# A change to a kernel

A Trainium2 kernel in raw Bass. Each change is traced through the code before it is run; then its result is given, and at the end why.

## The inputs

From the reference program:

~~~python
D_MODEL = 1024
BATCH = 1
SEQ = 256
DEPTH = 2
MIX_WIDTH = D_MODEL
ATT_WIDTH = MIX_WIDTH // 2
FOURIER_WIDTH = MIX_WIDTH - ATT_WIDTH
N_HEADS = 8
HEAD_DIM = ATT_WIDTH // (2 * N_HEADS)
V_HEAD_DIM = 2 * HEAD_DIM
N_FGROUPS = 4
FGROUP_DIM = FOURIER_WIDTH // N_FGROUPS
IN_COLS = 3 * ATT_WIDTH + FOURIER_WIDTH
D_FF = ((8 * D_MODEL + 3 * 256 - 1) // (3 * 256)) * 256
Q_BLOCK = 128
LN_EPS = 1e-5
SUBLN_EPS = 1e-5
ALPHA = (2.0 * DEPTH) ** 0.25
BETA = (8.0 * DEPTH) ** -0.25
LAMBDA_STD = 0.1
DEPTH_2 = 1
N_ATTN_HEADS = 8
HEAD_DIM_2 = 64
ATTN_WIDTH = N_ATTN_HEADS * HEAD_DIM_2
N_CONV_GROUPS = 8
CONV_GROUP_DIM = 64
CONV_WIDTH = N_CONV_GROUPS * CONV_GROUP_DIM
CONV_KSIZE = 3
D_FF_2 = 2816
N_SUBLAYERS = 3
N_MOD = 3
EPS = 1e-6
FFN_RES_WEIGHT = 0.5
MIX_IN_WIDTH = 3 * CONV_WIDTH + 3 * ATTN_WIDTH + 2 * D_MODEL
_drawn_inputs = setup_inputs
def setup_inputs(seed=0):
    out = dict(first_inputs(seed))
    for name, value in second_inputs(seed + 1).items():
        if name != "x":
            out[name + "_2"] = value
    return out
def setup_inputs(seed=0):
    import zlib
    import numpy as np
    out = dict(_drawn_inputs(seed))
    spreads = {}
    factors = {'ln_in_g': 4.515,
     'ln_in_b': 3.253,
     'lam_params': 4.548,
     'subln_g': 8.0,
     'b_f': 8.0,
     'ln1_g': 3.511,
     'ln1_b': 3.409,
     'ln2_g': 3.604,
     'ln2_b': 3.498,
     'norm1_g_2': 8.0,
     'norm2_g_2': 7.262,
     'b_merge_2': 8.0,
     'norm3_g_2': 64.0,
     'final_g_2': 7.961,
     'w_attn_out_2': 3.144}
    for name, (base, spread) in spreads.items():
        noise = np.random.default_rng([zlib.crc32(name.encode()), seed]).standard_normal(out[name].shape)
        drawn = base * np.exp(spread * noise) if base else spread * noise
        out[name] = __import__('jax').numpy.asarray(drawn.astype(out[name].dtype))
    for name, factor in factors.items():
        out[name] = (out[name] * factor).astype(out[name].dtype)
    return out
~~~

## The kernel

This version passes the check below. Parts that the changes do not touch are left out, as marked.

~~~python
import math
from contextlib import ExitStack
import numpy as np
import concourse.bass as bass
from concourse import mybir
F32 = mybir.dt.float32
F32R = mybir.dt.float32r
BF16 = mybir.dt.bfloat16
ALU = mybir.AluOpType
ACT = mybir.ActivationFunctionType
AX_X = mybir.AxisListType.X
P = 128
S = 256
D = 1024
KT = D // P
DEPTH = 2
HEADS = 8
ATT = 512
HD = 32
VD = 64
GROUPS = 4
FF = 2816
FT = FF // (2 * P)
SLOTS = 3
CH = 2048
LAYER_CHUNKS = 8 + 4 + 3 * FT
MIX_CHUNKS = 20 + 2 + 2 + 4
N_CHUNKS = DEPTH * LAYER_CHUNKS + 2 * 3 * FT + MIX_CHUNKS
ADA_TILES = 18
ADA_STEPS = ADA_TILES // DEPTH
ALPHA = (2.0 * DEPTH) ** 0.25
LN_EPS = 1e-5
SUBLN_EPS = 1e-5
RMS_EPS = 1e-6
LN1_G, LN1_B, LN2_G, LN2_B, B_F, SUBLN, ONE_MINUS_LI, LAM_INIT, LAM_ROWS = 0, 8, 16, 24, 32, 36, 37, 38, 39
LAYER_COLS = LAM_ROWS + 4 * HD
LNI_G, LNI_B, C_COL, B_ADA, NORM_G, B_MERGE, CONV_W, FINAL_G = 0, 8, 16, 24, 96, 120, 136, 148
COMMON_COLS = FINAL_G + 8
IDENT, ONES_D, TRI, ONES, MASK, DFT_S, DFT_C = 0, 128, 256, 384, 512, 896, 1920
CONST_COLS = DFT_C + 256
DIST, SLOPES = 0, 512
CONST16_COLS = SLOPES + HEADS * P
V0, V1, Q0, K0, Q1, K1, U0, U1, O0, G0 = 0, 1, 2, 3, 4, 5, 6, 7, 8, 12
def fused_blocks(nc, xT, stream, ada, w_f, layer_params, common_params, consts32, consts16, outT):
    with ExitStack() as ctx:
        def sb(name, shape, dt=F32):
            return ctx.enter_context(nc.sbuf_tensor(name, shape, dt))
        def sem(name):
            return ctx.enter_context(nc.semaphore(name))
# ... lines 50 to 53 left out
        x_hi = sb("x_hi", [P, KT, S], F32R)
        x_lo = sb("x_lo", [P, KT, S], F32R)
# ... lines 56 to 59 left out
        wf = sb("wf", [P, GROUPS, P])
        lp = sb("lp", [P, LAYER_COLS])
# ... lines 62 to 75 left out
        def view(n, **dims):
            at = used[0]
            used[0] += n
            assert used[0] <= 14720
            return work[:, at:at + n]
# ... lines 81 to 95 left out
        ada_raw = view(KT * 512).rearrange("p (k n) -> p k n", k=KT)
# ... lines 97 to 122 left out
        B = [ctx.enter_context(nc.psum_tensor(f"bank{i}", [P, 512], F32)) for i in range(8)]
        STATS = B[7]
        RES = [B[4], B[5], B[2], B[3]]
# ... lines 126 to 132 left out
        params_landed = sem("params_landed")
        wf_landed = sem("wf_landed")
        ada_landed = sem("ada_landed")
        ada_step = sem("ada_step")
        ada_reduced = sem("ada_reduced")
        ada_kept = sem("ada_kept")
# ... lines 139 to 153 left out
        full_ready = sem("full_ready")
        x_ready = sem("x_ready")
        silu_done = sem("silu_done")
        hidden_ready = sem("hidden_ready")
        hid_hi_ready = sem("hid_hi_ready")
        hid_ready = sem("hid_ready")
# ... lines 160 to 166 left out
        a_ready = sem("a_ready")
        aT_done = sem("aT_done")
        aT_ready = sem("aT_ready")
        o_done = sem("o_done")
# ... lines 171 to 180 left out
        P_ready = sem("P_ready")
        f_done = sem("f_done")
        f_ready = sem("f_ready")
        y_done = sem("y_done")
        mix_f_hi = sem("mix_f_hi")
        mix_f_ready = sem("mix_f_ready")
# ... lines 187 to 210 left out
        def chunk(tiles, slot, kt):
            return tiles[slot][:, :].rearrange("p (k n) -> p k n", k=kt)
        def landed(t, j):
            return 16 * (t + (j // SLOTS + 1))
        MIX_T = (DEPTH * LAYER_CHUNKS + 3 * FT) // SLOTS
        FFN1_T = DEPTH * LAYER_CHUNKS // SLOTS
        assert LAYER_CHUNKS % SLOTS == 0 and (3 * FT) % SLOTS == 0
        LT = LAYER_CHUNKS // SLOTS
        block = ctx.enter_context(nc.Block())
        @block.sync
        def _(sp):
            sp.dma_start(c32[:, :], consts32).then_inc(consts_landed, 16)
            sp.dma_start(state[:, :, 0, :], xT.rearrange("(k p) n -> p k n", p=P)).then_inc(x_landed, 16)
            for s in range(SLOTS):
                sp.dma_start(raw[s][:, :], stream[s]).then_inc(raw_landed[s], 16)
            with sp.Fori(1, N_CHUNKS // SLOTS) as t:
                for s in range(SLOTS):
                    sp.wait_ge(lo_ready, 3 * t + (s - 2))
                    sp.dma_start(raw[s][:, :], stream[bass.ds(3 * t + s, 1)].rearrange("a p n -> (a p) n"))\
                      .then_inc(raw_landed[s], 16)
            for c in range(N_CHUNKS // SLOTS * SLOTS, N_CHUNKS):
                sp.wait_ge(lo_ready, c - 2)
                sp.dma_start(raw[c % SLOTS][:, :], stream[c]).then_inc(raw_landed[c % SLOTS], 16)
            for j in range(4):
                sp.wait_ge(out_ready, 2 * j + 2)
                sp.dma_start(outT[2 * j * P:(2 * j + 2) * P, :].rearrange("(k p) n -> p k n", p=P),
                             state[:, 2 * j:2 * j + 2, 1, :]).then_inc(stored, 16)
            sp.wait_ge(stored, 64)
        @block.gpsimd
        def _(pool):
            pool.dma_start(cp[:, :], common_params).then_inc(common_landed, 16)
            pool.dma_start(c16[:, :], consts16).then_inc(common_landed, 16)
            with pool.Fori(0, DEPTH) as l:
                pool.wait_ge(full_ready, 16 * l + 8)
                pool.wait_ge(x_ready, 16 * l + 8)
                pool.dma_start(lp[:, :], layer_params[bass.ds(l, 1)].rearrange("a p n -> (a p) n"))\
                    .then_inc(params_landed, 16)
                pool.dma_start(wf[:, :, :], w_f[bass.ds(l, 1)].rearrange("a g c d -> c (a g) d"))\
                    .then_inc(wf_landed, 16)
                with pool.Fori(0, ADA_STEPS) as i:
                    pool.wait_ge(ada_step, KT * ADA_STEPS * l + KT * i)
                    pool.dma_start(ada_raw, ada[bass.ds(ADA_STEPS * l + i, 1)].rearrange("a p k n -> (a p) k n"))\
                        .then_inc(ada_landed, 16)
        @block.tensor
        def _(pe):
            def passes(out, wh, wl, xh, xl, natural, start, stop):
                if natural:
                    pairs = ((xh, wh), (xh, wl), (xl, wh))
                else:
                    pairs = ((wh, xh), (wh, xl), (wl, xh))
                for i, (stationary, moving) in enumerate(pairs):
                    last = nc.tensor.matmul(out, stationary, moving, start=start and i == 0,
                                            stop=stop and i == 2, skip_group_check=True)
                return last
            def projection(t, j, bank, xh, xl, ks=range(KT), order=tuple(range(KT)), natural=False, before=None):
                if ks[0] == 0:
                    pe.wait_ge(lo_ready, 3 * t + (j + 1))
                wh, wl = chunk(w_hi, j % SLOTS, KT), chunk(w_lo, j % SLOTS, KT)
                for i in ks:
                    k = order[i]
                    if before is not None:
                        before(k)
                    for n in range(2):
                        cols = slice(n * P, (n + 1) * P)
                        if natural:
                            last = passes(bank[:, n * S:(n + 1) * S], wh[:, k, :], wl[:, k, :], xh[:, k, cols],
                                          xl[:, k, cols], True, i == 0 and n == 0, i == KT - 1)
                        else:
                            last = passes(bank[:, n * S:(n + 1) * S], wh[:, k, cols], wl[:, k, cols], xh[:, k, :],
                                          xl[:, k, :], False, i == 0 and n == 0, i == KT - 1)
                if ks[-1] == KT - 1:
                    last.then_inc(chunk_done, 1)
            def input_tile(n):
                return lambda k: pe.wait_ge(x_ready, 8 * n + (k + 1))
            def stats(n, j, rms):
                pe.wait_ge(squares_done, 4 * n + (j + 1))
                for k in (2 * j, 2 * j + 1):
                    if rms:
                        last = nc.tensor.matmul(STATS[:, S:2 * S], ones_over_d, state[:, k, 1, :],
                                                start=k == 0, stop=k == KT - 1, skip_group_check=True)
                    else:
                        last = nc.tensor.matmul(STATS[:, :], ones_over_d,
                                                state[:, k, :, :].rearrange("p a n -> p (a n)"),
                                                start=k == 0, stop=k == KT - 1, skip_group_check=True)
                if j == 3:
                    last.then_inc(stats_done, 1)
            def ffn_down(t, j, step, first=False, last_step=False, n_out=None, rms=False):
                pe.wait_ge(lo_ready, 3 * t + (j + 1))
                pe.wait_ge(hid_ready, step + 1)
                wh, wl = chunk(w_hi, j % SLOTS, 2), chunk(w_lo, j % SLOTS, 2)
                for n in range(KT):
                    cols = slice(n * P, (n + 1) * P)
                    for k in range(2):
                        last = passes(RES[n // 2][:, (n % 2) * S:(n % 2 + 1) * S], wh[:, k, cols], wl[:, k, cols],
                                      hid_hi[:, k, :], hid_lo[:, k, :], False, first and k == 0 and n % 2 == 0,
                                      last_step and k == 1)
                    if last_step and n % 2 == 1 and n < KT - 1:
                        last.then_inc(down_bank, 1)
                        if n > 1:
                            stats(n_out, n // 2 - 1, rms)
                last.then_inc(chunk_done, 1)
                if last_step:
                    stats(n_out, 2, rms)
                    stats(n_out, 3, rms)
            def ffn(t, j, f, n_in, n_out, rms, with_ada):
                def gate_up(t, j, i, before=None):
                    pe.wait_ge(silu_done, FT * f + i)
                    projection(t, j, B[0], x_hi, x_lo, before=before)
                    pe.wait_ge(hidden_ready, FT * f + i)
                    projection(t, j + 1, B[1], x_hi, x_lo)
                gate_up(t, j, 0, before=input_tile(n_in))
                gate_up(t, j + 2, 1)
                ffn_down(t, j + 4, FT * f, first=True)
                with pe.Fori(0, FT - 2) as i:
                    gate_up(t + i, j + 5, i + 2)
                    ffn_down(t + i, j + 7, FT * f + i + 1)
                    if with_ada:
                        pe.wait_ge(ada_step, KT * ADA_STEPS * f + KT * i + KT)
                        pe.wait_ge(ada_kept, ADA_STEPS * f + i)
                        for q in range(4):
                            last = nc.tensor.matmul(B[6][:, q:q + 1], ada_acc[:, q * P:(q + 1) * P], ones[:, 0:1],
                                                    start=True, stop=True, skip_group_check=True)
                        last.then_inc(ada_reduced, 1)
                ffn_down(t, j + 3 * FT - 1, FT * f + (FT - 1), last_step=True, n_out=n_out, rms=rms)
            pe.wait_ge(consts_landed, 16)
            pe.wait_ge(common_landed, 32)
            for j in range(4):
                stats(0, j, False)
            with pe.Fori(0, DEPTH) as l:
# ... lines 340 to 354 left out
                def transpose_a(h):
                    if h >= 1:
                        pe.wait_ge(aT_ready, 8 * l + h)
                    for m in range(2):
                        pe.wait_ge(a_ready, 16 * l + (2 * h + m + 1))
                        for kk in range(2):
                            last = nc.tensor.transpose(B[6][:, kk * S + m * P:kk * S + (m + 1) * P],
                                                       a_s[:, m, kk * P:(kk + 1) * P], ident)
                    last.then_inc(aT_done, 1)
                def values(h):
                    pe.wait_ge(aT_ready, 8 * l + (h + 1))
                    for m in range(2):
                        for kk in range(2):
                            last = nc.tensor.matmul(B[4 + m][:, h * VD:(h + 1) * VD], aT_s[:, kk, m * P:(m + 1) * P],
                                                    v_s[:, kk, h * VD:(h + 1) * VD], start=kk == 0, stop=kk == 1,
                                                    skip_group_check=True)
                    last.then_inc(o_done, 1)
                def fourier_tokens(g):
                    pe.wait_ge(P_ready, 4 * l + g)
                    for m in range(2):
                        last = nc.tensor.matmul(B[7][:, :], u_s[:, m, g * P:(g + 1) * P], dft_s[:, m, :],
                                                start=m == 0, stop=m == 1)
                    last.then_inc(P_done, 1)
                def fourier_features(g):
                    pe.wait_ge(P_ready, 4 * l + (g + 1))
                    pe.wait_ge(f_ready, 4 * l + g)
                    nc.tensor.matmul(B[0][:, 0:S], cos_c, P_s[:, 0:S], start=True, stop=False)
                    nc.tensor.matmul(B[0][:, 0:S], neg_sin_c, P_s[:, S:2 * S], start=False, stop=True)\
                        .then_inc(f_done, 1)
                def fourier_weights(g):
                    pe.wait_ge(f_ready, 4 * l + (g + 1))
                    pe.wait_ge(mix_f_ready, 4 * l + g)
                    nc.tensor.matmul(B[1][:, 0:S], wf[:, g, :], f_s, start=True, stop=True).then_inc(y_done, 1)
                def transpose_o(m):
                    pe.wait_ge(on_ready, 2 * l + (m + 1))
                    for e in range(4):
                        last = nc.tensor.transpose(B[2 + m][:, e * P:(e + 1) * P], on_s[:, m, e * P:(e + 1) * P],
                                                   ident)
                    last.then_inc(onT_done, 1)
                projection(t, V0, B[0], x_hi, x_lo, natural=True,
                           before=lambda k: pe.wait_ge(x_ready, 16 * l + (k + 1)))
                projection(t, V1, B[1], x_hi, x_lo, natural=True)
                for j in (Q0, K0):
                    pe.wait_ge(proj_evac, 8 * l + (j - 1))
# ... lines 399 to 423 left out
                fourier_features(1)
                pe.wait_ge(wf_landed, 16 * l + 16)
                fourier_weights(0)
                fourier_tokens(3)
# ... lines 428 to 434 left out
                def mixed_tile(k):
                    if k >= 4:
                        pe.wait_ge(mix_f_ready, 4 * l + (k - 3))
                    else:
                        pe.wait_ge(mix_a_ready, 2 * l + 2)
# ... lines 440 to 450 left out
            EV = 8 * DEPTH
            def z_scores(h):
                if h >= 2:
                    pe.wait_ge(z_read, h - 1)
                r = VD * (h % 2)
                q, k = qT[r:r + VD, h // 2, :], kT[r:r + VD, h // 2, :]
                bank = B[2 + h % 2]
                nc.tensor.matmul(bank[:, 0:S], k[:, 0:P], q, start=True, stop=True, skip_group_check=True)
                nc.tensor.matmul(bank[:, S:S + P], k[:, P:S], q[:, P:S], start=False, stop=True,
                                 skip_group_check=True).then_inc(z_done, 1)
            def remainders(h):
                pe.wait_ge(masked_ready, h + 1)
                if h >= 2:
                    pe.wait_ge(log_a_ready, h - 1)
                bank, sp_ = B[4 + h % 2], soft[:, h % 2, :]
                nc.tensor.matmul(bank[:, 0:S], tri, sp_[:, 0:S], start=True, stop=False, skip_group_check=True)
                nc.tensor.matmul(bank[:, P:S], ones, sp_[:, S:S + P], start=False, stop=True, skip_group_check=True)
                nc.tensor.matmul(bank[:, S:S + P], tri, sp_[:, S:S + P], start=False, stop=True,
                                 skip_group_check=True).then_inc(rem_done, 1)
            def values2(h):
                pe.wait_ge(a2_ready, h + 1)
                if h % 2 == 0 and h >= 4:
                    pe.wait_ge(o2_ready, h // 2 - 1)
                r = VD * (h % 2)
                out = B[6 + h // 2 % 2][r:r + VD, :]
                nc.tensor.matmul(out[:, 0:S], v_s[:, 0, h * VD:(h + 1) * VD], log_a[:, h % 2, 0:S], start=True,
                                 stop=False, skip_group_check=True)
                nc.tensor.matmul(out[:, P:S], v_s[:, 1, h * VD:(h + 1) * VD], log_a[:, h % 2, S:S + P], start=False,
                                 stop=True, skip_group_check=True).then_inc(o2_done, 1)
# ... lines 480 to 500 left out
            def out_projection(j, banks, xh, xl, first_tile, ready):
                pe.wait_ge(lo_ready, 3 * t + (j + 1))
                wh, wl = chunk(w_hi, (j) % SLOTS, 4), chunk(w_lo, (j) % SLOTS, 4)
                for k in range(4):
                    ready(k)
                    for n in range(4):
                        cols = slice(n * P, (n + 1) * P)
                        last = passes(banks[n // 2][:, (n % 2) * S:(n % 2 + 1) * S], wh[:, k, cols], wl[:, k, cols],
                                      xh[:, first_tile + k, :], xl[:, first_tile + k, :], False,
                                      k == 0 and n % 2 == 0, k == 3)
                last.then_inc(chunk_done, 1)
# ... lines 512 to 517 left out
            for j in range(4):
                projection(t, 24 + j, RES[j], x_hi, x_lo,
                           before=(lambda k: pe.wait_ge(merged_ready, k // 2 + 1)) if j == 0 else None)
                if j >= 1:
                    stats(7, j - 1, True)
# ... lines 523 to 525 left out
        def _(act):
            def split(t, j, first=False):
                act.wait_ge(raw_landed[j % SLOTS], landed(t, j))
                if not first:
                    act.wait_ge(chunk_done, 3 * t + (j - 2))
                nc.scalar.activation(w_hi[j % SLOTS][:, :], raw[j % SLOTS][:, :], ACT.Copy).then_inc(hi_ready, 1)
            def squares(n, j, ready):
                ready(j)
                nc.scalar.activation(state[:, 2 * j:2 * j + 2, 1, :], state[:, 2 * j:2 * j + 2, 0, :], ACT.Square)\
                    .then_inc(squares_done, 1)
            def after_residual(m):
                return lambda j: act.wait_ge(resid_done, 4 * m + (j + 1))
            def norm(n, shift, full):
                act.wait_ge(var_ready, n + 1)
                nc.scalar.activation(rstd[:, :], var[:, :], ACT.Sqrt).then_inc(std_ready, 1)
                for k in range(KT):
                    act.wait_ge(scaled, 8 * n + (k + 1))
                    nc.scalar.activation(x_hi[:, k, :], state[:, k, 1, :], ACT.Identity, bias=shift(k))\
                        .then_inc(x_hi_ready, 1)
                    if full:
                        nc.scalar.activation(state[:, k, 0, :], state[:, k, 1, :], ACT.Identity, bias=shift(k))\
                            .then_inc(full_ready, 1)
            def ffn(t, j, f, final=False):
                def after_gate(t, j, step):
                    act.wait_ge(chunk_done, 3 * t + (j + 1))
                    act.wait_ge(hidden_ready, step)
                    nc.scalar.activation(gate_act, B[0][:, :], ACT.Silu).then_inc(silu_done, 1)
                def hidden_hi(step):
                    act.wait_ge(hidden_ready, step + 1)
                    nc.scalar.activation(hid_hi[:, :, :].rearrange("p k n -> p (k n)"), hidden, ACT.Copy)\
                        .then_inc(hid_hi_ready, 1)
                def step(t, j, n, last=False):
                    after_gate(t, j, n)
                    split(t, j + 3)
                    if not last:
                        split(t, j + 4)
                    act.wait_ge(chunk_done, 3 * t + (j + 3))
                    hidden_hi(n)
                    if not last:
                        split(t, j + 5)
                after_gate(t, j, FT * f)
                split(t, j + 3)
                split(t, j + 4)
                hidden_hi(FT * f)
                after_gate(t, j + 2, FT * f + 1)
                split(t, j + 5)
                split(t, j + 6)
                act.wait_ge(chunk_done, 3 * t + (j + 5))
                hidden_hi(FT * f + 1)
                split(t, j + 7)
                with act.Fori(0, FT - 2 - (1 if final else 0)) as i:
                    step(t + i, j + 5, FT * f + i + 2)
                if final:
                    step(t + (FT - 3), j + 5, FT * f + (FT - 1), last=True)
# ... lines 580 to 587 left out
            with act.Fori(0, DEPTH) as l:
                t = LT * l
                def evacuate(j):
                    act.wait_ge(chunk_done, 3 * t + (j + 1))
                    bank = B[j % 2][:, :].rearrange("p (m n) -> p m n", m=2)
                    half = 0 if j in (V0, U0, Q0, K0) else 1
                    if j in (V0, V1, U0, U1):
                        out = (v_s if j in (V0, V1) else u_s)[:, :, half * S:(half + 1) * S]
                    else:
                        out = (qT if j in (Q0, Q1) else kT)[:, 2 * half:2 * half + 2, :]
                    scale = HD ** -0.5 if j in (Q0, Q1) else 1.0
                    nc.scalar.activation(out, bank, ACT.Copy, scale=scale).then_inc(proj_evac, 1)
                    split(t, j + 3)
                def exps(h):
                    act.wait_ge(a_ready, 16 * l + 2 * h)
                    for c in range(2):
                        act.wait_ge(neg_max_ready, 16 * l + (2 * h + c + 1))
                        for m in range(2):
                            last = nc.scalar.activation(probs[:, m, c, :], B[2 + c][:, m * S:(m + 1) * S], ACT.Exp,
                                                        bias=neg_max[:, c, m:m + 1],
                                                        accum_out=sums[:, m, c:c + 1])
                        last.then_inc(probs_ready, 1)
                def keep_P(g):
                    act.wait_ge(P_done, 4 * l + (g + 1))
                    act.wait_ge(f_done, 4 * l + g)
                    nc.scalar.activation(P_s, B[7][:, :], ACT.Copy).then_inc(P_ready, 1)
                def mix_fourier(g):
                    act.wait_ge(y_done, 4 * l + (g + 1))
                    nc.scalar.activation(mix_hi[:, 4 + g, :], B[1][:, 0:S], ACT.Identity,
                                         bias=lp[:, B_F + g:B_F + g + 1]).then_inc(mix_f_hi, 1)
                for j in (V0, V1, Q0, K0):
                    evacuate(j)
                act.wait_ge(lam_step, 2 * l + 2)
                nc.scalar.activation(lam_exp, lam_sum, ACT.Exp).then_inc(lam_exp_ready, 1)
                for s in range(9):
                    if s >= 1:
                        exps(s - 1)
                    if s < 8 and s % 2 == 1:
                        evacuate(Q1 + s // 2)
                keep_P(0)
                keep_P(1)
                act.wait_ge(o_done, 8 * l + 8)
                for m in range(2):
                    last = nc.scalar.activation(on_s[:, m, :], B[4 + m][:, :], ACT.Square)
# ... lines 632 to 654 left out
                split(t, LAYER_CHUNKS + 2)
            act.wait_ge(x_ready, 8 * 5)
            act.wait_ge(full_ready, 8 * 5)
            for j in range(4):
                squares(5, j, lambda j: None)
# ... lines 660 to 678 left out
            def log1p_exp(h):
                act.wait_ge(z_done, h + 1)
                if h >= 2:
                    act.wait_ge(z_read, h - 1)
                buf = remain[:, h % 2, :]
                nc.scalar.activation(buf, B[2 + h % 2][:, 0:384], ACT.Abs).then_inc(soft_step, 1)
                act.wait_ge(soft_step, 3 * h + 1)
                nc.scalar.activation(buf, buf, ACT.Exp, scale=-1.0).then_inc(soft_step, 1)
                act.wait_ge(soft_step, 3 * h + 2)
                nc.scalar.activation(buf, buf, ACT.Ln, bias=1.0).then_inc(soft_step, 1)
            def exp_a(h):
                act.wait_ge(log_a_ready, h + 1)
                nc.scalar.activation(log_a[:, h % 2, :], log_a[:, h % 2, :], ACT.Exp).then_inc(a_exp_ready, 1)
            def heads_hi(p):
                act.wait_ge(o2_done, 2 * p + 2)
                nc.scalar.activation(mix_hi[:, p, :], B[6 + p % 2][:, 0:S], ACT.Copy).then_inc(o2_hi, 1)
            def conv_round(n):
                act.wait_ge(conv_step, 4 * n + 4)
                nc.scalar.activation(mix_hi[:, 4 + n, :], conv_y[:, n, :], ACT.Copy).then_inc(conv_hi, 1)
# ... lines 698 to 745 left out
        def _(dve):
            def split(t, j):
                dve.wait_ge(hi_ready, 3 * t + (j + 1))
                nc.vector.tensor_tensor(w_lo[j % SLOTS][:, :], raw[j % SLOTS][:, :],
                                        w_hi[j % SLOTS][:, :].bitcast(F32), ALU.subtract).then_inc(lo_ready, 1)
            def norm_stats(n, eps, rms):
                dve.wait_ge(stats_done, n + 1)
                if rms:
                    nc.vector.tensor_scalar(var[:, :], STATS[:, S:2 * S], eps, None, ALU.add).then_inc(var_ready, 1)
                else:
                    nc.vector.tensor_copy(mean[:, :], STATS[:, 0:S]).then_inc(mean_ready, 1)
# ... lines 757 to 763 left out
            def norm(n, gain, shift, rms):
                norm_stats(n, RMS_EPS if rms else LN_EPS, rms)
                def center(k):
                    nc.vector.tensor_tensor(state[:, k, 1, :], state[:, k, 0, :], mean[:, :], ALU.subtract)\
                        .then_inc(centered, 1)
                if not rms:
                    center(0)
                    center(1)
                dve.wait_ge(std_ready, n + 1)
                nc.vector.reciprocal(rstd[:, :], rstd[:, :]).then_inc(rstd_ready, 1)
                dve.wait_ge(rstd_ready, n + 1)
                for k in range(KT + 1):
                    if k < KT:
                        if not rms:
                            dve.wait_ge(centered, 8 * n + (k + 1))
                        nc.vector.scalar_tensor_tensor(state[:, k, 1, :], state[:, k, 0 if rms else 1, :], gain(k),
                                                       rstd[:, :], ALU.mult, ALU.mult).then_inc(scaled, 1)
                        if not rms and k + 2 < KT:
                            center(k + 2)
                    if k >= 1:
                        dve.wait_ge(x_hi_ready, 8 * n + k)
                        nc.vector.scalar_tensor_tensor(x_lo[:, k - 1, :], state[:, k - 1, 1, :], shift(k - 1),
                                                       x_hi[:, k - 1, :].bitcast(F32), ALU.add, ALU.subtract)\
                            .then_inc(x_ready, 1)
            def residual(j, add, ready):
                ready(j)
# ... lines 790 to 795 left out
                    for m in range(2):
                        k = 2 * j + m
                        last = nc.vector.scalar_tensor_tensor(state[:, k, 0, :], bank[:, m, :], gates[:, add, k:k + 1],
                                                              state[:, k, 0, :], ALU.mult, ALU.add)
                last.then_inc(resid_done, 1)
            def ffn(t, j, f, with_ada, final=False):
                def after_up(t, j, n):
                    dve.wait_ge(chunk_done, 3 * t + (j + 2))
                    dve.wait_ge(silu_done, n + 1)
                    dve.wait_ge(hid_ready, n)
                    nc.vector.tensor_tensor(hidden, gate_act, B[1][:, :], ALU.mult).then_inc(hidden_ready, 1)
                def hidden_lo(n):
                    dve.wait_ge(hidden_ready, n + 1)
                    dve.wait_ge(hid_hi_ready, n + 1)
                    nc.vector.tensor_tensor(hid_lo[:, :, :].rearrange("p k n -> p (k n)"), hidden,
                                            hid_hi[:, :, :].rearrange("p k n -> p (k n)").bitcast(F32), ALU.subtract)\
                        .then_inc(hid_ready, 1)
                def ada_tile(i):
                    a = ADA_STEPS * f + i
                    dve.wait_ge(ada_landed, 16 * a + 16)
                    nc.vector.tensor_scalar(ada_acc[:, :], ada_raw[:, 0, :], c_act[:, 0:1], None, ALU.mult)\
                        .then_inc(ada_step, 1)
                    for k in range(1, KT):
                        dve.wait_ge(ada_step, KT * a + k)
                        nc.vector.scalar_tensor_tensor(ada_acc[:, :], ada_raw[:, k, :], c_act[:, k:k + 1],
                                                       ada_acc[:, :], ALU.mult, ALU.add).then_inc(ada_step, 1)
                def ada_keep(i):
                    a = ADA_STEPS * f + i
                    dve.wait_ge(ada_reduced, a + 1)
                    nc.vector.tensor_copy(mods[:, bass.ds(4 * a, 4)], B[6][:, 0:4]).then_inc(ada_kept, 1)
                def step(t, j, n, i, last=False):
                    split(t, j + 3)
                    if with_ada:
                        ada_tile(i)
                    after_up(t, j, n)
                    if not last:
                        split(t, j + 4)
                    dve.wait_ge(chunk_done, 3 * t + (j + 3))
                    hidden_lo(n)
                    if not last:
                        split(t, j + 5)
                    if with_ada:
                        ada_keep(i)
                split(t, j + 3)
                after_up(t, j, FT * f)
                split(t, j + 4)
                hidden_lo(FT * f)
                split(t, j + 5)
                after_up(t, j + 2, FT * f + 1)
                split(t, j + 6)
                dve.wait_ge(chunk_done, 3 * t + (j + 5))
                hidden_lo(FT * f + 1)
                split(t, j + 7)
                with dve.Fori(0, FT - 2 - (1 if final else 0)) as i:
                    step(t + i, j + 5, FT * f + i + 2, i)
                if final:
                    step(t + (FT - 3), j + 5, FT * f + (FT - 1), None, last=True)
            def after_down(t, j, f):
                return lambda b: (dve.wait_ge(down_bank, 3 * f + (b + 1)) if b < 3
                                  else dve.wait_ge(chunk_done, 3 * t + (j + 1)))
# ... lines 856 to 858 left out
            dve.wait_ge(x_landed, 16)
            for j in range(SLOTS):
                split(0, j)
            norm(0, lambda k: cp[:, LNI_G + k:LNI_G + k + 1], lambda k: cp[:, LNI_B + k:LNI_B + k + 1], False)
            with dve.Fori(0, DEPTH) as l:
                t = LT * l
                dve.wait_ge(params_landed, 16 * l + 16)
                rows = lp[:, LAM_ROWS:LAM_ROWS + 4 * HD]
                nc.vector.tensor_tensor(lam_prod[:, :], rows[:, 0:2 * HD], rows[:, 2 * HD:4 * HD], ALU.mult)\
                    .then_inc(lam_step, 1)
                dve.wait_ge(lam_step, 2 * l + 1)
                nc.vector.reduce_sum(lam_sum, lam_prod[:, :].rearrange("p (a n) -> p a n", a=2), AX_X)\
                    .then_inc(lam_step, 1)
                nc.vector.tensor_scalar(subg, lp[:, SUBLN:SUBLN + 1], lp[:, ONE_MINUS_LI:ONE_MINUS_LI + 1], None,
                                        ALU.mult)
                def unit_max(h, c):
                    dve.wait_ge(scores_done, 16 * l + (2 * h + c + 1))
                    nc.vector.reduce_max(row_max[:, c, :], B[2 + c][:, :].rearrange("p (m n) -> p m n", m=2), AX_X)\
                        .then_inc(row_max_done, 1)
                def unit_neg(h, c):
                    dve.wait_ge(row_max_done, 16 * l + (2 * h + c + 1))
                    nc.vector.tensor_scalar(neg_max[:, c, :], row_max[:, c, :], -1.0, None, ALU.mult)\
                        .then_inc(neg_max_ready, 1)
                def unit_combine(h, m):
                    u = 16 * l + (2 * h + m)
                    dve.wait_ge(probs_ready, 16 * l + (2 * h + 2))
                    nc.vector.reciprocal(inv_sums[:, m, :], sums[:, m, :]).then_inc(inv_ready, 1)
                    dve.wait_ge(inv_ready, u + 1)
                    nc.vector.tensor_scalar(probs[:, m, 1, :], probs[:, m, 1, :], inv_sums[:, m, 1:2], lam, ALU.mult,
                                            ALU.mult).then_inc(second_ready, 1)
                    dve.wait_ge(second_ready, u + 1)
                    if h >= 1:
                        dve.wait_ge(aT_done, 8 * l + h)
                    nc.vector.scalar_tensor_tensor(a_s[:, m, :], probs[:, m, 0, :], inv_sums[:, m, 0:1],
                                                   probs[:, m, 1, :], ALU.mult, ALU.subtract).then_inc(a_ready, 1)
                def keep_aT(h):
                    dve.wait_ge(aT_done, 8 * l + (h + 1))
                    dve.wait_ge(o_done, 8 * l + h)
                    nc.vector.tensor_copy(aT_s[:, :, :].rearrange("p k n -> p (k n)"), B[6][:, :])\
                        .then_inc(aT_ready, 1)
                def keep_f(g):
                    dve.wait_ge(f_done, 4 * l + (g + 1))
                    dve.wait_ge(y_done, 4 * l + g)
                    nc.vector.tensor_copy(f_s, B[0][:, 0:S]).then_inc(f_ready, 1)
                def mix_fourier(g):
                    dve.wait_ge(mix_f_hi, 4 * l + (g + 1))
                    nc.vector.scalar_tensor_tensor(mix_lo[:, 4 + g, :], B[1][:, 0:S], lp[:, B_F + g:B_F + g + 1],
                                                   mix_hi[:, 4 + g, :].bitcast(F32), ALU.add, ALU.subtract)\
                        .then_inc(mix_f_ready, 1)
                for j in (V0, V1, Q0, K0):
                    split(t, j + 3)
                dve.wait_ge(lam_exp_ready, l + 1)
                nc.vector.tensor_scalar(lam, lam_exp[:, 0:1], lam_exp[:, 1:2], lp[:, LAM_INIT:LAM_INIT + 1],
                                        ALU.subtract, ALU.add)
                for s in range(9):
                    if s >= 1:
# ... lines 915 to 948 left out
                for m in range(2):
                    dve.wait_ge(mix_a_hi, 2 * l + (m + 1))
                    out = mix_lo[:, 0:4, m * P:(m + 1) * P]
                    nc.vector.scalar_tensor_tensor(out, B[2 + m][:, :].rearrange("p (e n) -> p e n", e=4), subg,
                                                   mix_hi[:, 0:4, m * P:(m + 1) * P].bitcast(F32), ALU.mult,
                                                   ALU.subtract).then_inc(mix_a_ready, 1)
                dve.wait_ge(full_ready, 16 * l + 8)
                for j in range(4):
                    residual(j, None, lambda j: dve.wait_ge(chunk_done, 3 * t + (O0 + j + 1)))
                    if j < 3:
                        split(t, O0 + j + 3)
# ... lines 960 to 962 left out
                ffn(t, G0, l, True)
                dve.wait_ge(full_ready, 16 * l + 16)
                for j in range(4):
                    residual(j, None, after_down(t, LAYER_CHUNKS - 1, l))
                norm(2 * l + 2, lambda k: lp[:, LN2_G + k:LN2_G + k + 1], lambda k: lp[:, LN2_B + k:LN2_B + k + 1],
                     False)
                split(t, LAYER_CHUNKS + 2)
            dve.wait_ge(ada_kept, ADA_TILES)
            nc.vector.tensor_tensor(mods[:, :], mods[:, :], cp[:, B_ADA:B_ADA + 72], ALU.add).then_inc(mods_step, 1)
            dve.wait_ge(mods_step, 1)
# ... lines 973 to 981 left out
            def modulated_norm(n, i):
                norm(n, lambda k: gains[:, i, k:k + 1], lambda k: mods[:, 24 * i + k:24 * i + k + 1], True)
            dve.wait_ge(full_ready, 8 * 5)
            modulated_norm(5, 0)
            ffn(FFN1_T, 0, 2, False)
# ... lines 987 to 1008 left out
            def subtract_remainder(h):
                dve.wait_ge(rem_done, h + 1)
                dve.wait_ge(z_read, h + 1)
                nc.vector.tensor_tensor(log_a[:, h % 2, :], log_a[:, h % 2, :], B[4 + h % 2][:, 0:384],
                                        ALU.subtract).then_inc(log_a_ready, 1)
            def mask_a(h):
                dve.wait_ge(a_exp_ready, h + 1)
                nc.vector.tensor_tensor(log_a[:, h % 2, :], log_a[:, h % 2, :], mask, ALU.mult).then_inc(a2_ready, 1)
            def heads_lo(p):
                dve.wait_ge(o2_hi, p + 1)
                nc.vector.tensor_tensor(mix_lo[:, p, :], B[6 + p % 2][:, 0:S], mix_hi[:, p, :].bitcast(F32),
                                        ALU.subtract).then_inc(o2_ready, 1)
            def conv(i):
                dve.wait_ge(chunk_done, 3 * t + 11 + i)
                dve.wait_ge(proj_evac, 8 * DEPTH + 10)
                nc.vector.tensor_tensor(vpad[:, 2 * i:2 * i + 2, 2:S + 2],
                                        B[i][:, :].rearrange("p (m n) -> p m n", m=2), gate_c[:, 2 * i:2 * i + 2, :],
# ... lines 1026 to 1028 left out
                for n in (2 * i, 2 * i + 1):
                    y = conv_y[:, n, :]
                    tap = [cp[:, CONV_W + 4 * w + n:CONV_W + 4 * w + n + 1] for w in range(3)]
                    nc.vector.tensor_scalar(y, vpad[:, n, 0:S], tap[0], None, ALU.mult).then_inc(conv_step, 1)
                    for w in (1, 2):
                        dve.wait_ge(conv_step, 4 * n + w)
# ... lines 1035 to 1058 left out
            for j, banks in ((20, B[2:4]), (21, B[4:6])):
                dve.wait_ge(chunk_done, 3 * t + j + 1)
                dve.wait_ge(proj_evac, 8 * DEPTH + 18)
                for q in range(2):
                    p = 2 * (j - 20) + q
# ... lines 1064 to 1105 left out
def _tiles(w, kt, cols):
    k, n = w.shape
    a = w.reshape(k // (kt * P), kt, P, n // cols, cols)
    return a.transpose(0, 3, 2, 1, 4).reshape(-1, P, kt * cols)
def _ffn_chunks(w_gu, w_down):
    gate, up, down = _tiles(w_gu[:, :FF], KT, 256), _tiles(w_gu[:, FF:], KT, 256), _tiles(w_down, 2, D)
    order = [gate[0], up[0], gate[1], up[1], down[0]]
    for i in range(2, FT):
        order += [gate[i], up[i], down[i - 1]]
    return order + [down[FT - 1]]
def _columns(v):
    return np.asarray(v).reshape(-1, P).T
# ... lines 1118 to 1141 left out
def kernel(**inputs):
# ... lines 1143 to 1162 left out
    layer_params = np.zeros((DEPTH, P, LAYER_COLS), np.float32)
# ... lines 1164 to 1190 left out
    ins = [nc.dram_tensor(k, v.shape, mybir.dt.from_np(v.dtype), kind="ExternalInput").ap() for k, v in arrays.items()]
    outT = nc.dram_tensor("outT", (D, S), F32, kind="ExternalOutput").ap()
# ... lines 1193 to 1196 left out
~~~

## The check

Each version is built for the chip and then run in the instruction-level simulator with its race detector on. The run must end, and the outputs must be finite and agree with the reference within bounds. A version can fail by a data race, a semaphore race, a deadlock, NaN or inf, wrong values, a read of memory that it has not written, or a refusal by the build. The simulator fills memory that was never written with NaN and refuses most reads of bytes that still belong to an earlier tile.

## Change 1, to the kernel above

~~~diff
--- before.py
+++ after.py
@@ -240,17 +240,10 @@
         def _(pool):
             pool.dma_start(cp[:, :], common_params).then_inc(common_landed, 16)
             pool.dma_start(c16[:, :], consts16).then_inc(common_landed, 16)
-            with pool.Fori(0, DEPTH) as l:
-                pool.wait_ge(full_ready, 16 * l + 8)
-                pool.wait_ge(x_ready, 16 * l + 8)
-                pool.dma_start(lp[:, :], layer_params[bass.ds(l, 1)].rearrange("a p n -> (a p) n"))\
-                    .then_inc(params_landed, 16)
-                pool.dma_start(wf[:, :, :], w_f[bass.ds(l, 1)].rearrange("a g c d -> c (a g) d"))\
-                    .then_inc(wf_landed, 16)
-                with pool.Fori(0, ADA_STEPS) as i:
-                    pool.wait_ge(ada_step, KT * ADA_STEPS * l + KT * i)
-                    pool.dma_start(ada_raw, ada[bass.ds(ADA_STEPS * l + i, 1)].rearrange("a p k n -> (a p) k n"))\
-                        .then_inc(ada_landed, 16)
+            pool.dma_start(ada_raw, ada[0]).then_inc(ada_landed, 16)
+            with pool.Fori(1, ADA_TILES) as a:
+                pool.wait_ge(ada_step, KT * a)
+                pool.dma_start(ada_raw, ada[bass.ds(a, 1)].rearrange("a p k n -> (a p) k n")).then_inc(ada_landed, 16)
         @block.tensor
         def _(pe):
             def passes(out, wh, wl, xh, xl, natural, start, stop):
@@ -313,12 +306,13 @@
                     stats(n_out, 2, rms)
                     stats(n_out, 3, rms)
             def ffn(t, j, f, n_in, n_out, rms, with_ada):
-                def gate_up(t, j, i, before=None):
+                def gate_up(t, j, i):
                     pe.wait_ge(silu_done, FT * f + i)
-                    projection(t, j, B[0], x_hi, x_lo, before=before)
+                    projection(t, j, B[0], x_hi, x_lo)
                     pe.wait_ge(hidden_ready, FT * f + i)
                     projection(t, j + 1, B[1], x_hi, x_lo)
-                gate_up(t, j, 0, before=input_tile(n_in))
+                projection(t, j, B[0], x_hi, x_lo, before=input_tile(n_in))
+                projection(t, j + 1, B[1], x_hi, x_lo)
                 gate_up(t, j + 2, 1)
                 ffn_down(t, j + 4, FT * f, first=True)
                 with pe.Fori(0, FT - 2) as i:
@@ -326,7 +320,6 @@
                     ffn_down(t + i, j + 7, FT * f + i + 1)
                     if with_ada:
                         pe.wait_ge(ada_step, KT * ADA_STEPS * f + KT * i + KT)
-                        pe.wait_ge(ada_kept, ADA_STEPS * f + i)
                         for q in range(4):
                             last = nc.tensor.matmul(B[6][:, q:q + 1], ada_acc[:, q * P:(q + 1) * P], ones[:, 0:1],
                                                     start=True, stop=True, skip_group_check=True)
@@ -370,20 +363,23 @@
                                                     skip_group_check=True)
                     last.then_inc(o_done, 1)
                 def fourier_tokens(g):
-                    pe.wait_ge(P_ready, 4 * l + g)
+                    if g >= 1:
+                        pe.wait_ge(P_ready, 4 * l + g)
                     for m in range(2):
                         last = nc.tensor.matmul(B[7][:, :], u_s[:, m, g * P:(g + 1) * P], dft_s[:, m, :],
                                                 start=m == 0, stop=m == 1)
                     last.then_inc(P_done, 1)
                 def fourier_features(g):
                     pe.wait_ge(P_ready, 4 * l + (g + 1))
-                    pe.wait_ge(f_ready, 4 * l + g)
+                    if g >= 1:
+                        pe.wait_ge(f_ready, 4 * l + g)
                     nc.tensor.matmul(B[0][:, 0:S], cos_c, P_s[:, 0:S], start=True, stop=False)
                     nc.tensor.matmul(B[0][:, 0:S], neg_sin_c, P_s[:, S:2 * S], start=False, stop=True)\
                         .then_inc(f_done, 1)
                 def fourier_weights(g):
                     pe.wait_ge(f_ready, 4 * l + (g + 1))
-                    pe.wait_ge(mix_f_ready, 4 * l + g)
+                    if g >= 1:
+                        pe.wait_ge(mix_f_ready, 4 * l + g)
                     nc.tensor.matmul(B[1][:, 0:S], wf[:, g, :], f_s, start=True, stop=True).then_inc(y_done, 1)
                 def transpose_o(m):
                     pe.wait_ge(on_ready, 2 * l + (m + 1))
@@ -546,9 +542,10 @@
                         nc.scalar.activation(state[:, k, 0, :], state[:, k, 1, :], ACT.Identity, bias=shift(k))\
                             .then_inc(full_ready, 1)
             def ffn(t, j, f, final=False):
-                def after_gate(t, j, step):
+                def after_gate(t, j, step, first=False):
                     act.wait_ge(chunk_done, 3 * t + (j + 1))
-                    act.wait_ge(hidden_ready, step)
+                    if not first:
+                        act.wait_ge(hidden_ready, step)
                     nc.scalar.activation(gate_act, B[0][:, :], ACT.Silu).then_inc(silu_done, 1)
                 def hidden_hi(step):
                     act.wait_ge(hidden_ready, step + 1)
@@ -563,7 +560,7 @@
                     hidden_hi(n)
                     if not last:
                         split(t, j + 5)
-                after_gate(t, j, FT * f)
+                after_gate(t, j, FT * f, first=True)
                 split(t, j + 3)
                 split(t, j + 4)
                 hidden_hi(FT * f)
@@ -599,7 +596,8 @@
                     nc.scalar.activation(out, bank, ACT.Copy, scale=scale).then_inc(proj_evac, 1)
                     split(t, j + 3)
                 def exps(h):
-                    act.wait_ge(a_ready, 16 * l + 2 * h)
+                    if h >= 1:
+                        act.wait_ge(a_ready, 16 * l + 2 * h)
                     for c in range(2):
                         act.wait_ge(neg_max_ready, 16 * l + (2 * h + c + 1))
                         for m in range(2):
@@ -609,14 +607,21 @@
                         last.then_inc(probs_ready, 1)
                 def keep_P(g):
                     act.wait_ge(P_done, 4 * l + (g + 1))
-                    act.wait_ge(f_done, 4 * l + g)
+                    if g >= 1:
+                        act.wait_ge(f_done, 4 * l + g)
                     nc.scalar.activation(P_s, B[7][:, :], ACT.Copy).then_inc(P_ready, 1)
                 def mix_fourier(g):
                     act.wait_ge(y_done, 4 * l + (g + 1))
                     nc.scalar.activation(mix_hi[:, 4 + g, :], B[1][:, 0:S], ACT.Identity,
                                          bias=lp[:, B_F + g:B_F + g + 1]).then_inc(mix_f_hi, 1)
-                for j in (V0, V1, Q0, K0):
+                evacuate(V0)
+                act.dma_start(lp[:, :], layer_params[bass.ds(l, 1)].rearrange("a p n -> (a p) n"))\
+                   .then_inc(params_landed, 16)
+                act.dma_start(wf[:, :, :], w_f[bass.ds(l, 1)].rearrange("a g c d -> c (a g) d"))\
+                   .then_inc(wf_landed, 16)
+                for j in (V1, Q0, K0):
                     evacuate(j)
+                act.wait_ge(params_landed, 16 * l + 16)
                 act.wait_ge(lam_step, 2 * l + 2)
                 nc.scalar.activation(lam_exp, lam_sum, ACT.Exp).then_inc(lam_exp_ready, 1)
                 for s in range(9):
@@ -799,10 +804,11 @@
                                                               state[:, k, 0, :], ALU.mult, ALU.add)
                 last.then_inc(resid_done, 1)
             def ffn(t, j, f, with_ada, final=False):
-                def after_up(t, j, n):
+                def after_up(t, j, n, first=False):
                     dve.wait_ge(chunk_done, 3 * t + (j + 2))
                     dve.wait_ge(silu_done, n + 1)
-                    dve.wait_ge(hid_ready, n)
+                    if not first:
+                        dve.wait_ge(hid_ready, n)
                     nc.vector.tensor_tensor(hidden, gate_act, B[1][:, :], ALU.mult).then_inc(hidden_ready, 1)
                 def hidden_lo(n):
                     dve.wait_ge(hidden_ready, n + 1)
@@ -837,7 +843,7 @@
                     if with_ada:
                         ada_keep(i)
                 split(t, j + 3)
-                after_up(t, j, FT * f)
+                after_up(t, j, FT * f, first=True)
                 split(t, j + 4)
                 hidden_lo(FT * f)
                 split(t, j + 5)
@@ -862,6 +868,7 @@
             norm(0, lambda k: cp[:, LNI_G + k:LNI_G + k + 1], lambda k: cp[:, LNI_B + k:LNI_B + k + 1], False)
             with dve.Fori(0, DEPTH) as l:
                 t = LT * l
+                split(t, V0 + 3)
                 dve.wait_ge(params_landed, 16 * l + 16)
                 rows = lp[:, LAM_ROWS:LAM_ROWS + 4 * HD]
                 nc.vector.tensor_tensor(lam_prod[:, :], rows[:, 0:2 * HD], rows[:, 2 * HD:4 * HD], ALU.mult)\
@@ -893,19 +900,21 @@
                                                    probs[:, m, 1, :], ALU.mult, ALU.subtract).then_inc(a_ready, 1)
                 def keep_aT(h):
                     dve.wait_ge(aT_done, 8 * l + (h + 1))
-                    dve.wait_ge(o_done, 8 * l + h)
+                    if h >= 1:
+                        dve.wait_ge(o_done, 8 * l + h)
                     nc.vector.tensor_copy(aT_s[:, :, :].rearrange("p k n -> p (k n)"), B[6][:, :])\
                         .then_inc(aT_ready, 1)
                 def keep_f(g):
                     dve.wait_ge(f_done, 4 * l + (g + 1))
-                    dve.wait_ge(y_done, 4 * l + g)
+                    if g >= 1:
+                        dve.wait_ge(y_done, 4 * l + g)
                     nc.vector.tensor_copy(f_s, B[0][:, 0:S]).then_inc(f_ready, 1)
                 def mix_fourier(g):
                     dve.wait_ge(mix_f_hi, 4 * l + (g + 1))
                     nc.vector.scalar_tensor_tensor(mix_lo[:, 4 + g, :], B[1][:, 0:S], lp[:, B_F + g:B_F + g + 1],
                                                    mix_hi[:, 4 + g, :].bitcast(F32), ALU.add, ALU.subtract)\
                         .then_inc(mix_f_ready, 1)
-                for j in (V0, V1, Q0, K0):
+                for j in (V1, Q0, K0):
                     split(t, j + 3)
                 dve.wait_ge(lam_exp_ready, l + 1)
                 nc.vector.tensor_scalar(lam, lam_exp[:, 0:1], lam_exp[:, 1:2], lp[:, LAM_INIT:LAM_INIT + 1],
~~~

### Trace

1. The diff, hunk by hunk.
 - Pool: the `lp` and `wf` loads leave the queue with their waits `full_ready >= 16l+8` and `x_ready >= 16l+8`. `ada[0]` loads into `ada_raw` with no wait, then a = 1..17 wait for `ada_step >= 8a`.
 - PE `ffn`: the first gate/up pair loses `silu_done >= FT*f` (B[0]) and `hidden_ready >= FT*f` (B[1]).
 - PE ada matmuls: `ada_kept` wait removed (B[6] columns 0:4).
 - PE Fourier: the g=0 waits on `P_ready`, `f_ready`, `mix_f_ready` go (B[7], B[0], B[1]).
 - ACT: the first `after_gate` loses its `hidden_ready` wait (`gate_act`), `exps(0)` its `a_ready` wait (`probs`), `keep_P(0)` its `f_done` wait (`P_s`).
 - ACT: `lp` and `wf` DMAs are issued after `evacuate(V0)`, and a `params_landed` wait is added before `lam_exp`.
 - DVE: the first `after_up` loses `hid_ready` (`hidden`), `keep_aT(0)` loses `o_done` (`aT_s`), `keep_f(0)` loses `y_done` (`f_s`). `split(t, V0+3)` moves ahead of the params wait.

2. Ada tiles. The old threshold was 72l+8i with a = 9l+i, so it equals 8a. Tile 1 waits for 8, tile 9 for 72, tile 17 for 136. DVE makes eight increments per tile (`tensor_scalar`, then k = 1..7), so 8a means tile a-1 is fully read. DVE waits `ada_landed >= 16a+16`, and DMA a+1 is issued only after those steps, so one DMA at a time feeds that semaphore. Total 18 loads, as before.

3. Can the early `ada[0]` or `ada[9]` hit another view of `work`? Lines 81 to 95 are left out. The printed `view` only advances `used[0]`. Formerly tile 0 could land while attention 0 ran, so only the span before norm 0 ends is new for tile 0; tile 9 may now land between the FFN's end and norm 2. Printed norm code touches `state`, `mean`, `var`, `rstd`, `x_hi`, `x_lo`; no conflict is visible.

4. Does removing `ada_kept` let PE overwrite B[6] before the copy? PE at i still waits `ada_step >= 72f+8i+8`. For f=0, i=1 that is 16. On DVE the order is `ada_keep(0)`, then `ada_tile(1)`, whose last increment makes 16. The Trainium skill gives VectorE a strict FIFO queue, and the `lam` and `subg` writes already rely on a later completion carrying earlier ones. So the B[6] read is over at 16. For f=1, i=0 the value 80 comes after DVE's `keep_aT(7)` of layer 1. `ada_acc` is rewritten only after `ada_reduced`. Closed.

5. First gate/up of an FFN. For f=0 the removed waits were for zero. For f=1, silu 11 was consumed by DVE's `after_up`, then `hidden_lo`, `ffn_down` and norm 2 followed. PE's `input_tile` waits for `x_ready`, made later on DVE. Within the layer, B[0] was last read by `keep_f(3)` (`f_ready`, awaited by `fourier_weights(3)`), and B[1] by both `mix_fourier(3)` (`mix_f_ready` 4l+4, awaited by `mixed_tile(7)`). For f=2, `x_ready` of norm 5 follows FFN 1's last reads; for f=3 the merged norm's `x_ready` follows FFN 2's. The mixer's own readers were never covered by the removed values. `gate_up(...,1)` still waits FT*f+1. Closed.

6. ACT first `after_gate`: the last reader of `gate_act` was DVE at FT*f-1; ACT has since waited for `var_ready` and `scaled` of later norms. DVE first `after_up`: `hidden_lo` number FT*f raised `hid_ready`, PE waited for it in `ffn_down`, and DVE waited for that `chunk_done` in `after_down`. Closed.

7. Layer-start waits at l=1.
 - `P_ready >= 4`: `fourier_features(3)` of layer 0 waited for it on PE.
 - `f_ready >= 4`: `fourier_weights(3)` waited. `mix_f_ready >= 4`: `mixed_tile` waited.
 - `exps(0)`: `neg_max_ready >= 17` comes from DVE after all layer 0 reads of `probs`.
 - `keep_P(0)` waits `P_done >= 5`, `keep_aT(0)` `aT_done >= 9`, `keep_f(0)` `f_done >= 5`. All are PE completions later than the old reads, and the skill says matmuls complete in program order. All closed.

8. Can the moved split deadlock? DVE: `split(3)` waits `hi_ready >= 3t+4`, raised by ACT inside `evacuate(V0)`. That needs `chunk_done >= 3t+1`, hence PE's V0, hence splits and norm already issued by DVE. ACT then issues `lp`; DVE sees 16l+16, does the lambda products, then splits 4, 5, 6. ACT waits for `lam_step` only after K0, which needs split 3, already done. No cycle, and each chunk is split once, in order.

9. New `lp` and `wf` readers. DVE waits for `params_landed` before `rows` and its other uses; ACT now waits too, before `mix_fourier`. PE waits for `wf_landed` before `fourier_weights(0)`. In layer 1 each DMA is issued after `chunk_done` of V0, so the waits for 16 are past and 32 needs both DMAs. No semaphore ambiguity.

10. Does the layer 1 `lp` DMA overwrite bytes still being read? Layer 0's last readers are in norm 2. DVE's shift reads end at `x_ready` 24, and V0 waits for 17..24. ACT's `x_hi` reads reach DVE through `x_hi_ready` 24. ACT's last `full` activation (k=7, `bias=shift(k)`) comes after `x_hi` 7 and raises `full_ready` to 24. The old pool queue waited for exactly that; no printed ACT wait between norm 2 and the new DMA does. V0 does not depend on it.

11. What stands between on ACT: `split(t, LAYER_CHUNKS + 2)`, the wait for `chunk_done` of V0, V0's evacuation, `split(t, 3)`, then the DMA. ScalarE is a FIFO, but the skill says a sequencer waits for dispatch and not for completion, so the DMA trigger has no stated edge from activation k=7. In time the gap is large: V0's matmuls follow DVE's last `x_lo`, while activation k=7 covers only 256 columns and directly follows `x_hi` 7. Corruption is very unlikely; a checker that demands a semaphore edge from an engine read to a DMA of the same queue would report it. Whether this one does is not shown.

12. `wf` at l=1: its last reader is PE's `fourier_weights(3)`, before the V0 matmul whose `chunk_done` ACT awaited. Closed.

13. Weighing. Every removed wait is implied by a later one, the counts agree and no cycle arises. The riskiest new access is the layer 1 `lp` write against the k=7 bias read on ACT; it follows in queue order, behind the V0 wait and two later activations, but without its own semaphore. If anything fails, it is a reported data race there. The forecast leans to a pass, with that doubt kept.

Verdict before the run: it passes the check (chance of passing: 64 in 100).

### Result

The version failed with a data race.

~~~text
RaceCondition: Single-core race (core 0)
WRITE(lp) without proper synchronization with prior op READ(lp) which is Activation instruction #189, but this WRITE is only synchronized with Activation instructions through #188. The current op is SDMA packets on HWDGE queue of Activation (qActDynamicHW) engines 0,1,2,3,4,5,6,7,8,9,10,11,12,13,14,15 (#2 on engine 0).
Prior Instruction I-4658 : ACT Activation out=[dt.float32@state_set+3584:[[4096, 128], [1, 256]]] in=[dt.float32@state_set+3840:[[4096, 128], [1, 256]], dt.float32@lp_set+31:[[167, 128], [1, 1]], 1, 0] func=ActivationFunctionType.Identity  update:S[full_ready]++1
Current Instruction I-4207 : ACT DMACopy out=[dt.float32@lp_set:[[167, 128], [1, 167]], R64[Activation_bcreg0_lo:Activation_bcreg0_hi]] in=[dt.float32@layer_params_set:R[Activation_tmp_4205][[167, 128], [1, 167]], R64[Activation_bcreg0_lo:Activation_bcreg0_hi]] queue=qActDynamicHW mode=Copy oob_is_err=True cce_op=AluOpType.bypass single_packet=False ant_dge_precooked=True  update:S[params_landed]+=16
~~~

## Trying a fix

Steps 10 and 11 found this fault: I-4658 (Activation #189) is the k=7 bias read, through `lp_set+31`, and I-4207 is the moved `lp` DMA, synchronized only through #188. The DMA needs `full_ready >= 16l+8`, placed on ACT because ACT now issues it.

~~~diff
--- before.py
+++ after.py
@@ -616,4 +616,5 @@
                                          bias=lp[:, B_F + g:B_F + g + 1]).then_inc(mix_f_hi, 1)
                 evacuate(V0)
+                act.wait_ge(full_ready, 16 * l + 8)
                 act.dma_start(lp[:, :], layer_params[bass.ds(l, 1)].rearrange("a p n -> (a p) n"))\
                    .then_inc(params_landed, 16)
~~~

In layer 1 the wait asks for 24, which the k=7 activation of norm 2 raises on completion, so the reported read is closed. DVE's reads remain covered through `x_ready` and V0's `chunk_done`. The increments come from earlier ACT instructions, so no cycle arises; layer 0 asks for 8. The remaining risk is a second fault hidden so far, chiefly the early `ada_raw` loads against left-out views of `work`. Chance of passing: 85 in 100.

The patched version passed the check.

The run confirms that awaiting `full_ready` before the `lp` load removes the reported race; the patched version was not run on a chip. The patch cures the fault and keeps the move to ACT's queue. The `wf` load and `evacuate(V1)` now stand behind the same wait, though they did not need that edge. The early `ada_raw` loads passed in this run, with the views of `work` still left out.

## Why change 1 failed

The Trainium skill gives the rule in its PSUM page: the sequencer waits for earlier instructions to be dispatched, not to complete, so queue position does not order a DMA behind an engine read. The awaited completion must be that of the last read, or of a later compute instruction or drain, on the same FIFO engine. V0's chain stops one activation short of it. Before the change, Pool's `pool.wait_ge(full_ready, 16 * l + 8)` supplied the edge.

On a chip the order is not guaranteed. But DVE's last `x_lo` and V0's k = 7 matmuls lie between #188 and the DMA, so the read has probably ended. Harm is not run.

The trace in hindsight. Steps 10 and 11 found the pair and the missing `full_ready` edge. Step 13 then set them aside: "The forecast leans to a pass, with that doubt kept." Step 11 weighed elapsed time and step 13 queue order, while the check fails on a DMA write that no awaited completion or drain orders behind an engine's read of the same bytes. Step 13's "Every removed wait is implied by a later one" is false: no later wait implies the removed `full_ready` wait before the layer 1 `lp` load, as step 10 had found.

Step 11 lists three activations between the bias read and the DMA: `split(t, LAYER_CHUNKS + 2)`, the V0 evacuation and `split(t, 3)`. None has a completion awaited before the DMA in the failing version.

Step 11's "V0's matmuls follow DVE's last `x_lo`" holds only for the k = 7 matmuls, since `before` waits tile by tile.

To carry over. When a DMA moves to the queue of an engine that reads its destination, find a wait that covers the completion of that engine's very last read. A wait reached through the activation just before it, or a long time gap, does not order the write.
